# A change to a kernel

A Trainium2 kernel in Tile. Each change is traced through the code before it is run; then its result is given, and at the end why.

## The inputs

From the reference program:

~~~python
D_MODEL = 1024
BATCH = 1
SEQ = 512
DEPTH = 1
SB_HEADS = 8
SB_HEAD_DIM = 64
SB_WIDTH = SB_HEADS * SB_HEAD_DIM
SB_BLOCK = 128
GDN_HEADS = 4
GDN_HEAD_DIM = 128
GDN_WIDTH = GDN_HEADS * GDN_HEAD_DIM
GDN_CHUNK = 64
CONV_K = 4
EPS = 1e-6
SPLIT_SIZES = (3 * SB_WIDTH, SB_WIDTH, 3 * GDN_WIDTH, GDN_WIDTH, GDN_HEADS, GDN_HEADS, D_MODEL, D_MODEL)
N_IN = 3 * SB_WIDTH + SB_WIDTH + 3 * GDN_WIDTH + GDN_WIDTH + 2 * GDN_HEADS + 2 * D_MODEL
DIFF_HEADS = 4
DIFF_HEAD_DIM = 64
DIFF_WIDTH = DIFF_HEADS * 2 * DIFF_HEAD_DIM
FOX_HEADS = 8
FOX_HEAD_DIM = 64
FOX_WIDTH = FOX_HEADS * FOX_HEAD_DIM
MIX_WIDTH = DIFF_WIDTH + FOX_WIDTH
IN_COLS = 3 * DIFF_WIDTH + 3 * FOX_WIDTH + FOX_HEADS
D_FF = 4 * D_MODEL
N_BUCKETS = 32
MAX_DISTANCE = 128
Q_BLOCK = 128
NEG = -1e30
_drawn_inputs = setup_inputs
def setup_inputs(seed=0):
    out = dict(first_inputs(seed))
    for name, value in second_inputs(seed + 1).items():
        if name != "x":
            out[name + "_2"] = value
    return out
def setup_inputs(seed=0):
    import zlib
    import numpy as np
    out = dict(_drawn_inputs(seed))
    spreads = {}
    factors = {'b_f_2': 39.216, 'lam_q1_2': 26.158, 'lam_k1_2': 2.782, 'lam_q2_2': 8.0, 'lam_k2_2': 8.0}
    for name, (base, spread) in spreads.items():
        noise = np.random.default_rng([zlib.crc32(name.encode()), seed]).standard_normal(out[name].shape)
        drawn = base * np.exp(spread * noise) if base else spread * noise
        out[name] = __import__('jax').numpy.asarray(drawn.astype(out[name].dtype))
    for name, factor in factors.items():
        out[name] = (out[name] * factor).astype(out[name].dtype)
    return out
~~~

## The kernel

This version passes the check below. Parts that the changes do not touch are left out, as marked.

~~~python
import math
from contextlib import ExitStack
import concourse.bass as bass
import concourse.tile as tile
from concourse import mybir
from concourse._compat import with_exitstack
F32 = mybir.dt.float32
F32R = mybir.dt.float32r
AF = mybir.ActivationFunctionType
ALU = mybir.AluOpType
P = 128
S = 512
D = 1024
NT = S // P
KD = D // P
# ... lines 16 to 18 left out
HD = 64
HG = 4
HF = 4
N_BUCKETS = 32
# ... lines 23 to 25 left out
class Net:
# ... lines 27 to 46 stand in the diff
        c = lambda n, shape, dt=F32: cp.tile(list(shape), dt, tag=n, name=n)
# ... lines 48 to 65 left out
        nc.vector.tensor_copy(self.ones_r, self.ones)
# ... lines 67 to 73 stand in the diff
        nc.gpsimd.memset(self.eps, EPS)
# ... lines 75 to 97 left out
    def bcast_row(self, ap, n, tag, bufs=1):
        t = self.t(self.cp, [P, n], F32, tag, bufs)
        self.nc.sync.dma_start(out=t, in_=ap.unsqueeze(0).to_broadcast([P, n]))
        return t
    def load_w(self, src, r0, c0, n=256, extra=None, nk=4):
        nc = self.nc
        ne = extra[1] if extra else 0
        rows = slice(r0, r0 + nk * P)
        raw = self.t(self.wp, [P, nk, n + ne], F32, "raw", 3)
        nc.sync.dma_start(
            out=raw[:, :, :n], in_=src[rows, c0:c0 + n].rearrange("(k p) n -> p k n", p=P)
        )
        if extra:
            nc.sync.dma_start(
                out=raw[:, :, n:],
                in_=src[rows, extra[0]:extra[0] + ne].rearrange("(k p) n -> p k n", p=P),
            )
        hi = self.t(self.wp, [P, nk, n + ne], F32R, "whi", 2)
        lo = self.t(self.wp, [P, nk, n + ne], F32R, "wlo", 2)
        nc.scalar.copy(hi, raw)
# ... lines 118 to 124 stand in the diff
        for i, (lh, ll, rh, rl) in enumerate(pairs):
# ... lines 126 to 138 stand in the diff
        ps = self.bank("mm")
# ... lines 140 to 147 stand in the diff
        nc = self.nc
        if scale is None:
            nc.scalar.copy(hi, ps)
            nc.vector.tensor_sub(lo, ps, hi.bitcast(F32))
        else:
            nc.scalar.activation(hi, ps, AF.Copy, scale=scale)
            nc.vector.scalar_tensor_tensor(
                out=lo, in0=ps, scalar=scale, in1=hi.bitcast(F32), op0=ALU.mult, op1=ALU.subtract
            )
    def sigmoid(self, s, x):
        nc = self.nc
        nc.scalar.activation(s, x, AF.Abs)
        nc.scalar.activation(s, s, AF.Exp, scale=-1.0)
# ... lines 161 to 168 stand in the diff
        nc = self.nc
        l = self.small(n)
        nc.scalar.activation(l, ss, AF.Ln, bias=self.eps, scale=1.0 / d)
# ... lines 172 to 178 stand in the diff
        nc.scalar.activation(h, x, AF.Square, accum_out=ss)
# ... lines 180 to 186 stand in the diff
            o = (slice(None), slice(4 * g, 4 * g + 4), slice(t * P, (t + 1) * P))
            self.split_ps(hT[0][o], hT[1][o], ps.rearrange("p (k n) -> p k n", k=4))
    def block1(self):
        nc, tc, a = self.nc, self.tc, self.a
        with ExitStack() as ctx:
# ... lines 192 to 201 stand in the diff
        w_in = a["w_in"][0]
        hT = self.hT
# ... lines 204 to 210 stand in the diff
        dt = self.bcast_row(a["dt_bias"][0], HG, "dt")
        self.gnw = self.bcast_row(a["gdn_norm_w"][0], GD, "gnw")
        self.gate = self.t(lp, [P, NT, S], F32, "s8")
# ... lines 214 to 234 left out
        nc.scalar.activation(l, l, AF.Ln, bias=1.0)
# ... lines 236 to 249 left out
        for which in "kqv":
            c0, ct0, f = dst[which]
            for u in range(2):
                w = self.load_cols(w_in, c0 + 256 * u)
                for j in range(2):
# ... lines 255 to 261 left out
                    acc = f(h)
                    nc.scalar.activation(acc, ps, AF.Copy, scale=tap(3))
                    for i in range(3):
                        nc.vector.scalar_tensor_tensor(
                            out=acc, in0=xp[:, i:i + S], scalar=tap(i), in1=acc,
# ... lines 267 to 286 stand in the diff
                    else:
                        nc.scalar.activation(r, r, AF.Exp, scale=-0.5, bias=self.lnqs)
                    nc.vector.tensor_mul(src, src, r)
    def g_chain(self):
        nc, tc, a, lp = self.nc, self.tc, self.a, self.lp
        N = NT * HG
# ... lines 293 to 299 stand in the diff
        ed = self.t(lp, [P, 3 * N], F32, "ed")
        nc.scalar.activation(ed, ps[:, :3 * N], AF.Exp)
        eg, er, et = ed[:, :N], ed[:, N:2 * N], ed[:, 2 * N:]
        be = self.t(lp, [P, N], F32, "be")
# ... lines 304 to 306 left out
        vb = self.t(lp, [P, NT, HG, P], F32, "s4")
# ... lines 308 to 314 stand in the diff
        M = self.t(lp, [P, NT, HG, P], F32, "s1")
        pitch = P * P + P
# ... lines 317 to 335 stand in the diff
                fill=0.0, base=0, channel_multiplier=1,
            )
            nc.gpsimd.tensor_tensor(out=v4(dec), in0=v4(dec), in1=bcol(self.beta, c), op=ALU.mult)
            nc.gpsimd.affine_select(
                out=v4(decT), in_=v4(decT), pattern=[[0, HG], [1, P]], compare_op=ALU.is_ge,
# ... lines 341 to 347 stand in the diff
                    nc.tensor.matmul(
                        pv[:, e], self.kq[:, h, 0, ck], self.kq[:, h, :, ck], start=True, stop=True
                    )
                hh = slice(2 * hp, 2 * hp + 2)
                nc.vector.tensor_tensor(out=M[:, c, hh], in0=pv[:, :, 0], in1=v4(dec)[:, hh], op=ALU.mult)
                nc.vector.tensor_tensor(out=intra[:, c, hh], in0=pv[:, :, 1], in1=v4(decT)[:, hh], op=ALU.mult)
# ... lines 354 to 360 stand in the diff
            nc.vector.tensor_tensor(out=kdec[:, c], in0=v4(ps), in1=bcol(er, c), op=ALU.mult)
        B = 16
        mb = self.t(lp, [P, B, B], F32, "mb")
        md_ap = md
        src = bass.AP(tensor=md_ap.tensor, offset=md_ap.offset, ap=[[B * P + B, P], [P, B], [1, B]])
# ... lines 366 to 388 left out
            in_=xd.rearrange("(n b) (r j) -> (b r) n j", b=8, j=P),
# ... lines 390 to 410 stand in the diff
                    out=E[:, c], in0=v4(pe), scalar=-1.0, in1=E[:, c], op0=ALU.mult, op1=ALU.add
                )
                nc.vector.scalar_tensor_tensor(
                    out=Dm[:, c], in0=v4(pd), scalar=-1.0, in1=Dm[:, c], op0=ALU.mult, op1=ALU.add
# ... lines 415 to 428 stand in the diff
            nc.scalar.activation(E[:H, c, :, H:], pv, AF.Copy, scale=-1.0)
        on = self.t(lp, [P, NT, HG, P], F32, "s6")
        st = None
        for c in range(NT):
# ... lines 433 to 468 stand in the diff
            if c:
                nc.vector.tensor_add(o, po, oi)
            else:
# ... lines 472 to 478 stand in the diff
            r = self.rstd(ss, HG, GD)
            nc.vector.tensor_tensor(
# ... lines 481 to 510 stand in the diff
            for t in range(NT):
                ps = self.proj_a(w, t, hT, 256)
# ... lines 513 to 548 stand in the diff
            nc.vector.scalar_tensor_tensor(
                out=l[:, :n], in0=z[:, :n], scalar=0.0, in1=l[:, :n], op0=ALU.max, op1=ALU.add
            )
            for kb, o, w in grp:
                m = (kb + 1) * P - q0(kb)
                nc.gpsimd.affine_select(
# ... lines 555 to 567 stand in the diff
            grp = self.SBG[gi]
            z = zs[gi]
            n = sum(w for _, _, w in grp)
            for kb, o, w in grp:
                for j in range(kb, NT):
                    gj, oj, wj = off[j]
                    lhs = self.ntri_r if j == kb else self.nones_r
                    oo = o + q0(j) - q0(kb)
                    for part in sps[gj]:
                        nc.tensor.matmul(
# ... lines 578 to 584 stand in the diff
                nc.gpsimd.affine_select(
# ... lines 586 to 593 stand in the diff
            for kb, o, w in grp:
                for vi, part in ((0, hi), (0, lo), (1, hi)):
                    nmm += 1
                    nc.tensor.matmul(
# ... lines 598 to 607 stand in the diff
        self.sgd = self.t(self.dp, [2, KD // 2, P, 2, S], F32, "sgd")
        for u in range(4):
            for which, c0 in enumerate((4104, 5128)):
# ... lines 611 to 617 stand in the diff
        nc, a, lp = self.nc, self.a, self.lp
# ... lines 619 to 639 left out
        pw = self.bcast_row(a["post_norm_w"][0], D, "nw")
# ... lines 641 to 649 stand in the diff
        ss = self.small(NT * 4, "ss", 2)
        for u in range(4):
            wu = self.load_cols(w, 256 * u)
            for t in range(NT):
                ps = self.bank("mm")
# ... lines 655 to 661 stand in the diff
                nc.vector.tensor_mul(y(t)[:, c], ps[:, :256], pw[:, c])
        for t in range(NT):
            s1 = self.small(1)
            nc.vector.tensor_reduce(out=s1, in_=ss[:, 4 * t:4 * t + 4], axis=mybir.AxisListType.X, op=ALU.add)
            r = self.rstd(s1, 1, D)
            x = self.x[:, t]
            nc.vector.scalar_tensor_tensor(out=x, in0=y(t), scalar=r, in1=x, op0=ALU.mult, op1=ALU.add)
    def block2(self):
        nc, tc, a = self.nc, self.tc, self.a
# ... lines 671 to 677 stand in the diff
                self.norm_T(self.x[:, t], wb, self.hT, t)
            self.tables2()
            self.attn2()
    def new_hT(self):
# ... lines 682 to 693 stand in the diff
        nc.vector.tensor_reduce(out=le, in_=pv, axis=mybir.AxisListType.X, op=ALU.add)
# ... lines 695 to 698 left out
        self.sg = self.t(lp, [P, 1], F32, "sg")
# ... lines 700 to 702 left out
        nc.vector.tensor_scalar(self.mean_r, self.ones, 1.0 / (2 * HD), None, ALU.mult)
        NB = N_BUCKETS
# ... lines 705 to 711 stand in the diff
        nc.sync.dma_start(out=oh, in_=a["onehot"])
        self.bias = self.t(lp, [P, HF, S], F32, "bias")
# ... lines 714 to 720 stand in the diff
# ... lines 721 to 725 left out
    def attn2(self):
        nc, a, lp = self.nc, self.a, self.lp
        w_in = a["w_in_2"][0]
        hT = self.hT
        def values(c0, extra=None):
            v = self.t(lp, [P, 2, NT, S], F32R, "v", 2)
            ex = None
            if extra:
                ex = self.t(lp, [P, NT, extra[1]], F32, "fl")
            for u in range(2):
                w = self.load_cols(w_in, c0 + 256 * u, extra=extra if u == 0 else None)
                n = 256 + (extra[1] if extra and u == 0 else 0)
                for t in range(NT):
                    ps = self.proj_a(w, t, hT, n)
                    c = slice(u * 256, (u + 1) * 256)
                    self.split_ps(v[:, 0, t, c], v[:, 1, t, c], ps[:, :256])
# ... lines 742 to 798 stand in the diff
        )
        nc.scalar.activation(s[:, :n], s[:, :n], AF.Exp, bias=m, scale=-1.0, accum_out=s1)
# ... lines 801 to 807 stand in the diff
# ... lines 808 to 811 left out
    def weighted(self, po, v, vc, hf):
        nc = self.nc
        a = self.aT[hf]
        nk = 2 * hf + 2
        for kb in range(nk):
            for x, (vi, ai) in enumerate(((0, 0), (0, 1), (1, 0))):
                nc.tensor.matmul(
                    po[:, 2 * P * hf:2 * P * (hf + 1)], v[:, vi, kb, vc], a[:, ai, kb],
# ... lines 820 to 826 stand in the diff
            n = (i + 1) * P
            sums = self.small(2)
# ... lines 829 to 836 left out
            nc.vector.scalar_tensor_tensor(
                out=p[0][:, :n], in0=p[0][:, :n], scalar=r[:, 0:1], in1=p[1][:, :n],
                op0=ALU.mult, op1=ALU.add,
            )
# ... lines 841 to 860 stand in the diff
        nc, a, lp = self.nc, self.a, self.lp
        F = 2 * HF
# ... lines 863 to 867 left out
        l = self.small(N, "fz", 4)
        nc.vector.scalar_tensor_tensor(out=l, in0=y, scalar=-1.0, in1=y, op0=ALU.mult, op1=ALU.min)
# ... lines 870 to 876 stand in the diff
# ... lines 877 to 880 left out
# ... lines 881 to 890 stand in the diff
    def fox_head(self, pr, e, qk, fv, mixf):
# ... lines 892 to 903 stand in the diff
                out=d, in_=d, pattern=[[-1, P]], compare_op=ALU.is_ge, fill=NEG, base=0, channel_multiplier=1
            )
            ps = self.scores(qk, pe, i)
            s1 = self.small(1)
            p = self.softmax(ps, fb[:, :n], n, s1)
            r = self.small(1)
            nc.vector.reciprocal(r, s1)
            nc.vector.tensor_scalar(p[:, :n], p[:, :n], r, None, ALU.mult)
# ... lines 912 to 918 stand in the diff
        nc, tc, a = self.nc, self.tc, self.a
        w_up, w_down = a["w_up_2"][0], a["w_down_2"][0]
        KF = w_up.shape[1] // P
# ... lines 922 to 933 stand in the diff
                bank = [None, None]
# ... lines 935 to 938 left out
                for j in range(2):
# ... lines 940 to 943 left out
                    us.append(ut)
            y0 = self.t(lp, [P, NT, S], F32, "y0")
# ... lines 946 to 960 stand in the diff
# ... lines 961 to 963 left out
                        else:
                            pend.append(step)
# ... lines 966 to 974 stand in the diff
                    s1 = self.small(1)
# ... lines 976 to 984 left out
        k, uh, ul, wh, wl = step
# ... lines 986 to 989 left out
    def build(self, upto=2):
        tc, ctx, nc, a = self.tc, self.ctx, self.nc, self.a
        self.cp = ctx.enter_context(tc.tile_pool(name="const", bufs=1))
# ... lines 993 to 1009 stand in the diff
# ... lines 1010 to 1017 left out
    half = N_BUCKETS // 2
# ... lines 1019 to 1047 left out
    shape = arrays["x"].shape
# ... lines 1049 to 1053 left out
~~~

## The check

Each version is built for the chip and then run in the instruction-level simulator with its race detector on. The run must end, and the outputs must be finite and agree with the reference within bounds. A version can fail by a data race, a semaphore race, a deadlock, NaN or inf, wrong values, a read of memory that it has not written, or a refusal by the build. The simulator fills memory that was never written with NaN and refuses most reads of bytes that still belong to an earlier tile. Tile gives a tile its slot at its first write; tiles of one tag take their slots in the order in which the code first writes them, while other ready work may be reordered; a deadlock over slots is found when the kernel is built. The race detector takes semaphore waits and drains, with what follows from them, as order. Queue order serves between TensorE's matmuls and transposes, except in the row-tile case below; on another engine it does not order a compute instruction's write after an earlier compute instruction's read, whatever the distance. It also counts as data races, when nothing orders them, two engines on one PSUM bank and 32-partition quadrant, reads included; two matmuls from different row tiles of one tiling mode into one bank and quadrant; and two Pool instructions in which different Q7 cores both read or both write the same 16 partitions, the cores being counted from each operand's start partition. A wait on an engine's compute instruction covers its earlier compute instructions. Most reads of SBUF or PSUM bytes last written under another tensor's name are refused, padding included.

## Change 1, to the kernel above

~~~diff
--- before.py
+++ after.py
@@ -27,20 +27,22 @@
     def __init__(self, ctx, tc, a, out):
         self.ctx, self.tc, self.nc, self.a, self.out = ctx, tc, tc.nc, a, out
         self.n = 0
-        self.bufs = {"tmp": 5, "tr": 4, "sgt": 2}
     def nm(self, s):
         self.n += 1
         return f"{s}_{self.n}"
     def t(self, pool, shape, dt, tag, bufs=1):
         return pool.tile(list(shape), dt, tag=tag, bufs=bufs, name=self.nm(tag))
-    def tmp(self, n=S, dt=F32, tag=None):
-        if tag is None:
-            tag = "tmp" if dt == F32 else "tr"
+    def tmp(self, tag, n=S, dt=F32):
         return self.t(self.tp, [P, n], dt, tag, self.bufs.get(tag, 1))
-    def small(self, n, tag="sm", bufs=8):
+    def small(self, n, tag="sm", bufs=16):
         return self.t(self.tp, [P, n], F32, tag, bufs)
     def bank(self, tag):
-        return self.t(self.ps, [P, S], F32, tag, {"mm": 2, "b": 6}[tag])
+        return self.t(self.ps, [P, S], F32, tag, self.banks[tag])
+    def psum(self, ctx, **banks):
+        self.banks = banks
+        self.ps = ctx.enter_context(
+            self.tc.tile_pool(name=self.nm("ps"), bufs=1, space=bass.MemoryType.PSUM)
+        )
     def consts(self):
         nc, a = self.nc, self.a
         cp = self.cp
@@ -67,7 +69,7 @@
         self.nones_r = c("nones_r", [P, P], F32R)
         nc.vector.tensor_scalar(self.nones_r, self.ones, -1.0, None, ALU.mult)
         self.ntri_r = c("ntri_r", [P, P], F32R)
-        tr = self.tmp(P)
+        tr = c("tr", [P, P])
         nc.vector.tensor_add(tr, self.gt, self.ident)
         nc.vector.tensor_scalar(self.ntri_r, tr, -1.0, None, ALU.mult)
         self.eps = c("eps", [P, 1])
@@ -118,7 +120,8 @@
         nc.vector.tensor_sub(lo, raw, hi.bitcast(F32))
         return hi, lo
     def load_cols(self, src, c0, rows=D, n=256, extra=None):
-        return [self.load_w(src, r0, c0, n, extra) for r0 in range(0, rows, 512)]
+        nk = 1024 // n
+        return [self.load_w(src, r0, c0, n, extra, nk) for r0 in range(0, rows, nk * P)]
     def mm3(self, ps, pairs, first=True):
         nc = self.nc
         n = len(pairs)
@@ -126,13 +129,19 @@
             nc.tensor.matmul(ps, lh, rh, start=(first and i == 0), stop=False, skip_group_check=not first)
             nc.tensor.matmul(ps, lh, rl, start=False, stop=False, skip_group_check=not first)
             nc.tensor.matmul(ps, ll, rh, start=False, stop=(i == n - 1), skip_group_check=not first)
+    @staticmethod
+    def ktiles(w):
+        b = 0
+        for wh, wl in w:
+            yield b, wh, wl
+            b += wh.shape[1]
     def proj_b(self, w, j, rhs, n0=0, n1=S, ps=None):
         ps = self.bank("mm") if ps is None else ps
         rh, rl = rhs
         c = slice(j * P, (j + 1) * P)
         self.mm3(ps[:, n0:n1], [
-            (w[k // 4][0][:, k % 4, c], w[k // 4][1][:, k % 4, c], rh[:, k, n0:n1], rl[:, k, n0:n1])
-            for k in range(4 * len(w))
+            (wh[:, k, c], wl[:, k, c], rh[:, b + k, n0:n1], rl[:, b + k, n0:n1])
+            for b, wh, wl in self.ktiles(w) for k in range(wh.shape[1])
         ])
         return ps
     def proj_a(self, w, t, lhs, n):
@@ -140,8 +149,8 @@
         lh, ll = lhs
         c = slice(t * P, (t + 1) * P)
         self.mm3(ps[:, :n], [
-            (lh[:, k, c], ll[:, k, c], w[k // 4][0][:, k % 4, :n], w[k // 4][1][:, k % 4, :n])
-            for k in range(4 * len(w))
+            (lh[:, b + k, c], ll[:, b + k, c], wh[:, k, :n], wl[:, k, :n])
+            for b, wh, wl in self.ktiles(w) for k in range(wh.shape[1])
         ])
         return ps
     def split_ps(self, hi, lo, ps, scale=None):
@@ -161,8 +170,8 @@
         nc.scalar.activation(s, s, AF.Ln, bias=1.0)
         nc.vector.scalar_tensor_tensor(out=s, in0=x, scalar=0.0, in1=s, op0=ALU.min, op1=ALU.subtract)
         nc.scalar.activation(s, s, AF.Exp)
-    def silu(self, x):
-        s = self.tmp()
+    def silu(self, x, tag):
+        s = self.tmp(tag)
         self.sigmoid(s, x)
         self.nc.vector.tensor_mul(x, x, s)
     def rstd(self, ss, n, d):
@@ -172,7 +181,7 @@
         r = self.small(n)
         nc.scalar.activation(r, l, AF.Exp, scale=-0.5)
         return r
-    def norm_T(self, x, wb, hT, t):
+    def norm_T(self, x, wb, hT, t, bank="t"):
         nc = self.nc
         h = self.t(self.wp, [P, D], F32, "h", 2)
         ss = self.small(1)
@@ -180,7 +189,7 @@
         r = self.rstd(ss, 1, D)
         nc.vector.scalar_tensor_tensor(out=h, in0=x, scalar=r, in1=wb, op0=ALU.mult, op1=ALU.mult)
         for g in range(2):
-            ps = self.bank("b")
+            ps = self.bank(bank)
             for j in range(4):
                 f = (4 * g + j) * P
                 nc.tensor.transpose(ps[:, j * P:(j + 1) * P], h[:, f:f + P], self.ident)
@@ -192,10 +201,16 @@
             lp = ctx.enter_context(tc.tile_pool(name="l1", bufs=1))
             self.lp = lp
             self.tp = ctx.enter_context(tc.tile_pool(name="l1t", bufs=1))
+            self.psum(ctx, mm=2, t=2, z=3, o=1)
+            self.bufs = {"g": 4, "l": 2, "av": 2, "ah": 2, "al": 2, "gsb": 2, "sgt": 1}
+            wb = self.bcast_row(a["pre_norm_w"][0], D, "nw")
+            self.new_hT()
+            for t in range(NT):
+                self.norm_T(self.x[:, t], wb, self.hT, t)
             self.g_proj()
             self.g_chain()
+            self.merges()
             self.sb()
-            self.merges()
             self.tail1()
     def g_proj(self):
         nc, a, lp = self.nc, self.a, self.lp
@@ -204,7 +219,7 @@
         cw = self.t(lp, [48, P], F32, "cw")
         nc.scalar.dma_start(out=cw, in_=a["conv_w"][0].rearrange("i (c p) -> (i c) p", p=P))
         self.taps = self.t(lp, [P, 48], F32, "taps")
-        ps = self.bank("b")
+        ps = self.bank("t")
         nc.tensor.transpose(ps[:, :48], cw, self.ident[:48, :48])
         nc.vector.tensor_copy(self.taps, ps[:, :48])
         al = self.bcast_row(a["a_log"][0], HG, "al")
@@ -267,20 +282,20 @@
                             op0=ALU.mult, op1=ALU.add,
                         )
             for h in range(HG):
-                self.silu(f(h))
+                self.silu(f(h), "g")
             if which != "v":
                 for h in range(HG):
                     src = f(h)
-                    sq = self.tmp()
+                    sq = self.tmp("g")
                     nc.scalar.activation(sq, src, AF.Square)
-                    hi = self.tmp(dt=F32R)
-                    lo = self.tmp(dt=F32R)
+                    hi = self.tmp("ah", dt=F32R)
+                    lo = self.tmp("al", dt=F32R)
                     nc.gpsimd.tensor_scalar(hi, sq, 1.0, 0.0, ALU.mult, ALU.add)
                     nc.vector.tensor_sub(lo, sq, hi.bitcast(F32))
-                    ps = self.bank("b")
+                    ps = self.bank("t")
                     nc.tensor.matmul(ps, self.ones_r, hi, start=True, stop=False)
                     nc.tensor.matmul(ps, self.ones_r, lo, start=False, stop=True)
-                    r = self.tmp()
+                    r = self.tmp("g")
                     nc.scalar.activation(r, ps, AF.Ln, bias=self.eps)
                     if which == "k":
                         nc.scalar.activation(r, r, AF.Exp, scale=-0.5)
@@ -293,7 +308,7 @@
         v4 = lambda ap: ap.rearrange("p (h d) -> p h d", h=HG)
         bcol = lambda t, c: t[:, c * HG:(c + 1) * HG].unsqueeze(2).to_broadcast([P, HG, P])
         bmask = lambda m: m.unsqueeze(1).to_broadcast([P, HG, P])
-        ps = self.bank("b")
+        ps = self.bank("t")
         nc.tensor.matmul(ps[:, 0:N], self.le, self.g, start=True, stop=True)
         nc.tensor.matmul(ps[:, N:2 * N], self.gt, self.g, start=True, stop=True)
         nc.tensor.matmul(ps[:, 2 * N:3 * N], self.ones, self.g, start=True, stop=True)
@@ -308,7 +323,7 @@
         intra = self.t(lp, [P, NT, HG, P], F32, "s5")
         for c in range(NT):
             ck = slice(c * P, (c + 1) * P)
-            ps = self.bank("b")
+            ps = self.bank("t")
             for h in range(HG):
                 nc.tensor.transpose(ps[:, h * P:(h + 1) * P], self.vT[:, h, ck], self.ident)
             nc.vector.tensor_tensor(out=vb[:, c], in0=v4(ps), in1=bcol(self.beta, c), op=ALU.mult)
@@ -317,19 +332,19 @@
         md = self.t(self.dp, [N, pitch], F32, "md")
         for c in range(NT):
             ck = slice(c * P, (c + 1) * P)
-            gs = self.tmp()
+            gs = self.tmp("g")
             nc.gpsimd.tensor_tensor(
                 out=v4(gs), in0=bmask(self.gt), in1=bcol(self.g, c), op=ALU.mult
             )
-            ps = self.bank("b")
+            ps = self.bank("t")
             nc.tensor.matmul(ps, self.le, gs, start=True, stop=True)
-            dec = self.tmp()
+            dec = self.tmp("g")
             nc.scalar.activation(dec, ps, AF.Exp)
-            ps = self.bank("b")
+            ps = self.bank("t")
             for h in range(HG):
                 hs = slice(h * P, (h + 1) * P)
                 nc.tensor.matmul(ps[:, hs], gs[:, hs], self.le, start=True, stop=True)
-            decT = self.tmp()
+            decT = self.tmp("g")
             nc.scalar.activation(decT, ps, AF.Exp)
             nc.gpsimd.affine_select(
                 out=v4(dec), in_=v4(dec), pattern=[[0, HG], [-1, P]], compare_op=ALU.is_gt,
@@ -341,7 +356,7 @@
                 fill=0.0, base=0, channel_multiplier=-1,
             )
             for hp in range(2):
-                ps = self.bank("b")
+                ps = self.bank("t")
                 pv = ps.rearrange("p (h w d) -> p h w d", h=2, w=2)
                 for e in range(2):
                     h = 2 * hp + e
@@ -354,7 +369,7 @@
             nc.sync.dma_start(
                 out=md[c * HG:(c + 1) * HG, 0:P * P].rearrange("h (i j) -> i h j", j=P), in_=M[:, c]
             )
-            ps = self.bank("b")
+            ps = self.bank("t")
             for h in range(HG):
                 nc.tensor.transpose(ps[:, h * P:(h + 1) * P], self.kq[:, h, 0, ck], self.ident)
             nc.vector.tensor_tensor(out=kbe[:, c], in0=v4(ps), in1=bcol(be, c), op=ALU.mult)
@@ -390,21 +405,21 @@
         )
         E = self.t(lp, [P, NT, HG, P], F32, "s7")
         for c in range(NT):
-            ps = self.bank("b")
+            ps = self.bank("t")
             for h in range(HG):
                 nc.tensor.transpose(ps[:, h * P:(h + 1) * P], Dm[:, c, h], self.ident)
             nc.scalar.copy(E[:, c], v4(ps))
         for s in (16, 32):
             for c in range(NT):
-                ps = self.bank("b")
+                ps = self.bank("t")
                 for h in range(HG):
                     nc.tensor.matmul(ps[:, h * P:(h + 1) * P], M[:, c, h], E[:, c, h], start=True, stop=True)
-                um = self.tmp()
+                um = self.tmp("g")
                 nc.vector.tensor_tensor(out=v4(um), in0=v4(ps), in1=bmask(self.pair[s]), op=ALU.mult)
-                pe = self.bank("b")
+                pe = self.bank("t")
                 for h in range(HG):
                     nc.tensor.matmul(pe[:, h * P:(h + 1) * P], Dm[:, c, h], um[:, h * P:(h + 1) * P], start=True, stop=True)
-                pd = self.bank("b")
+                pd = self.bank("t")
                 for h in range(HG):
                     nc.tensor.matmul(pd[:, h * P:(h + 1) * P], um[:, h * P:(h + 1) * P], Dm[:, c, h], start=True, stop=True)
                 nc.vector.scalar_tensor_tensor(
@@ -415,14 +430,14 @@
                 )
         H = P // 2
         for c in range(NT):
-            ps = self.bank("b")
+            ps = self.bank("t")
             pv = ps[:H, :HG * H].rearrange("p (h d) -> p h d", h=HG)
             for h in range(HG):
                 nc.tensor.matmul(pv[:, h], M[H:, c, h, :H], E[H:, c, h, H:], start=True, stop=True)
-            um = self.tmp()
+            um = self.tmp("g")
             uv = um[:H, :HG * H].rearrange("p (h d) -> p h d", h=HG)
             nc.scalar.copy(uv, pv)
-            ps = self.bank("b")
+            ps = self.bank("t")
             pv = ps[:H, :HG * H].rearrange("p (h d) -> p h d", h=HG)
             for h in range(HG):
                 nc.tensor.matmul(pv[:, h], Dm[:H, c, h, :H], uv[:, h], start=True, stop=True)
@@ -433,36 +448,36 @@
             ck = slice(c * P, (c + 1) * P)
             hs = [slice(h * P, (h + 1) * P) for h in range(HG)]
             if c:
-                ps = self.bank("b")
+                ps = self.bank("t")
                 for h in range(HG):
                     nc.tensor.matmul(ps[:, hs[h]], kbe[:, c, h], E[:, c, h], start=True, stop=True)
-                nwT = self.tmp()
+                nwT = self.tmp("g")
                 nc.scalar.activation(nwT, ps, AF.Copy, scale=-1.0)
-            pv = self.bank("b")
+            pv = self.bank("t")
             for h in range(HG):
                 nc.tensor.matmul(pv[:, hs[h]], E[:, c, h], vb[:, c, h], start=True, stop=(c == 0))
                 if c:
                     nc.tensor.matmul(pv[:, hs[h]], nwT[:, hs[h]], st[:, hs[h]], start=False, stop=True)
-            vn = self.tmp()
+            vn = self.tmp("g")
             nc.scalar.copy(vn, pv)
             if c:
-                po = self.bank("b")
+                po = self.bank("o")
                 for h in range(HG):
                     nc.tensor.matmul(po[:, hs[h]], self.kq[:, h, 1, ck], st[:, hs[h]], start=True, stop=True)
-                oi = self.tmp()
+                oi = self.tmp("g")
                 nc.vector.tensor_tensor(out=v4(oi), in0=v4(po), in1=bcol(eg, c), op=ALU.mult)
             if c < NT - 1:
-                pst = self.bank("b")
+                pst = self.bank("t")
                 for h in range(HG):
                     nc.tensor.matmul(pst[:, hs[h]], kdec[:, c, h], vn[:, hs[h]], start=True, stop=True)
                 ns = self.t(self.wp, [P, S], F32, "h", 2)
                 if c:
-                    sd = self.tmp()
+                    sd = self.tmp("g")
                     nc.vector.tensor_tensor(out=v4(sd), in0=v4(st), in1=bcol(et, c), op=ALU.mult)
                     nc.vector.tensor_add(ns, pst, sd)
                 else:
                     nc.vector.tensor_copy(ns, pst)
-            po = self.bank("b")
+            po = self.bank("o")
             for h in range(HG):
                 nc.tensor.matmul(po[:, hs[h]], intra[:, c, h], vn[:, hs[h]], start=True, stop=True)
             o = on[:, c].rearrange("p h d -> p (h d)")
@@ -472,7 +487,7 @@
                 nc.vector.tensor_copy(o, po)
             if c < NT - 1:
                 st = ns
-            sq = self.tmp()
+            sq = self.tmp("g")
             nc.gpsimd.tensor_tensor(out=sq, in0=o, in1=o, op=ALU.mult)
             ss = self.small(HG)
             nc.vector.tensor_reduce(out=ss, in_=v4(sq), axis=mybir.AxisListType.X, op=ALU.add)
@@ -481,30 +496,30 @@
                 out=on[:, c], in0=on[:, c], in1=r.unsqueeze(2).to_broadcast([P, HG, P]), op=ALU.mult
             )
         for c in range(NT):
-            self.silu(self.gate[:, c])
+            self.silu(self.gate[:, c], "g")
         self.oT = (self.t(lp, [P, HG, S], F32R, "s7"), self.t(lp, [P, HG, S], F32R, "s1"))
         for c in range(NT):
             o = on[:, c]
             gw = self.gate[:, c].rearrange("p (h d) -> p h d", h=HG)
             nc.gpsimd.tensor_tensor(out=gw, in0=gw, in1=bmask(self.gnw), op=ALU.mult)
             nc.vector.tensor_mul(o, o, gw)
-            ps = self.bank("b")
+            ps = self.bank("t")
             for h in range(HG):
                 nc.tensor.transpose(ps[:, h * P:(h + 1) * P], o[:, h], self.ident)
             ck = slice(c * P, (c + 1) * P)
             self.split_ps(self.oT[0][:, :, ck], self.oT[1][:, :, ck], v4(ps))
+    def qk_tile(self, pool, tag, bufs, w_in, cq, ck):
+        qk = self.t(pool, [P, 4, S], F32R, tag, bufs)
+        for i, (c0, scale) in enumerate(((ck, None), (cq, HD ** -0.5))):
+            w = self.load_cols(w_in, c0, n=P)
+            ps = self.proj_b(w, 0, self.hT)
+            b = 2 * (1 - i)
+            self.split_ps(qk[:, b], qk[:, b + 1], ps, scale)
+        return qk
     def sb(self):
         nc, a, lp = self.nc, self.a, self.lp
         w_in = a["w_in"][0]
         hT = self.hT
-        self.gsb = self.t(lp, [P, HG, S], F32, "s9")
-        for u in range(2):
-            w = self.load_cols(w_in, 1536 + 256 * u)
-            for j in range(2):
-                ps = self.proj_b(w, j, hT)
-                nc.vector.tensor_copy(self.gsb[:, 2 * u + j], ps)
-        for c in range(HG):
-            self.silu(self.gsb[:, c])
         v = self.t(self.big, [P, 2, NT, S], F32R, "xr")
         for u in range(2):
             w = self.load_cols(w_in, 1024 + 256 * u)
@@ -513,36 +528,36 @@
                 c = slice(u * 256, (u + 1) * 256)
                 self.split_ps(v[:, 0, t, c], v[:, 1, t, c], ps[:, :256])
         self.osb = (self.t(lp, [P, HG, S], F32R, "s5"), self.t(lp, [P, HG, S], F32R, "s8"))
-        for u in range(2):
-            qk = [self.t(lp, [P, 4, S], F32R, f"s{3 + j}") for j in range(2)]
-            for i, c0 in enumerate((512, 0)):
-                w = self.load_cols(w_in, c0 + 256 * u)
-                for j in range(2):
-                    ps = self.proj_b(w, j, hT)
-                    b = 2 * (1 - i)
-                    if i == 0:
-                        self.split_ps(qk[j][:, 2], qk[j][:, 3], ps)
-                    else:
-                        self.split_ps(qk[j][:, 0], qk[j][:, 1], ps, scale=HD ** -0.5)
-            for j in range(2):
-                for e in range(2):
-                    self.sb_head(2 * u + j, e, qk[j], v)
+        def prep(p):
+            qk = self.qk_tile(lp, f"s{3 + p % 2}", 1, w_in, P * p, 512 + P * p)
+            w = self.load_cols(w_in, 1536 + P * p, n=P)
+            ps = self.proj_b(w, 0, hT)
+            g = self.tmp("gsb")
+            self.sigmoid(g, ps)
+            nc.vector.tensor_mul(g, g, ps)
+            return qk, g
+        pairs = [prep(0), prep(1)]
+        for p in range(HG):
+            for e in range(2):
+                self.sb_head(p, e, *pairs[p], v)
+            if p + 2 < HG:
+                pairs.append(prep(p + 2))
     SBG = (((3, 0, 256), (2, 256, 256)), ((1, 0, 384),), ((0, 0, 512),))
-    def sb_head(self, p, e, qk, v):
+    def sb_head(self, p, e, qk, gate, v):
         nc, lp = self.nc, self.lp
         pe = slice(e * HD, (e + 1) * HD)
         q0 = lambda kb: min(kb, 2) * P
         off = {}
         zs, sps = [], []
         for gi, grp in enumerate(self.SBG):
-            z = self.bank("b")
+            z = self.bank("z")
             n = sum(w for _, _, w in grp)
             for kb, o, w in grp:
                 off[kb] = (gi, o, w)
                 kc = slice(kb * P, (kb + 1) * P)
                 qc = slice(q0(kb), S)
                 self.mm3(z[:, o:o + w], [(qk[pe, 2, kc], qk[pe, 3, kc], qk[pe, 0, qc], qk[pe, 1, qc])], first=(o == 0))
-            l = self.tmp()
+            l = self.tmp("l")
             nc.scalar.activation(l[:, :n], z[:, :n], AF.Abs)
             nc.scalar.activation(l[:, :n], l[:, :n], AF.Exp, scale=-1.0)
             nc.scalar.activation(l[:, :n], l[:, :n], AF.Ln, bias=1.0)
@@ -555,13 +570,13 @@
                     out=l[:, o:o + m], in_=l[:, o:o + m], pattern=[[1, m]], compare_op=ALU.is_gt,
                     fill=0.0, base=q0(kb) - kb * P, channel_multiplier=-1,
                 )
-            hi = self.tmp(n, F32R, tag=f"sph{gi}")
-            lo = self.tmp(n, F32R, tag=f"spl{gi}")
+            hi = self.tmp(f"sph{gi}", n, F32R)
+            lo = self.tmp(f"spl{gi}", n, F32R)
             nc.gpsimd.tensor_scalar(hi, l[:, :n], 1.0, 0.0, ALU.mult, ALU.add)
             nc.vector.tensor_sub(lo, l[:, :n], hi.bitcast(F32))
             zs.append(z)
             sps.append((hi, lo))
-        ps = self.bank("b")
+        ps = self.bank("o")
         order = (2, 1, 0)
         nmm = 0
         for gi in order:
@@ -578,7 +593,7 @@
                             z[:, oo:oo + wj], lhs, part[:, oj:oj + wj], start=False,
                             stop=(j == NT - 1 and part is sps[gj][1]), skip_group_check=True,
                         )
-            av = self.tmp()
+            av = self.tmp("av")
             nc.scalar.activation(av[:, :n], z[:, :n], AF.Exp)
             for kb, o, w in grp:
                 m = (kb + 1) * P - q0(kb)
@@ -586,8 +601,8 @@
                     out=av[:, o:o + m], in_=av[:, o:o + m], pattern=[[1, m]], compare_op=ALU.is_gt,
                     fill=0.0, base=q0(kb) - kb * P, channel_multiplier=-1,
                 )
-            hi = self.tmp(n, F32R)
-            lo = self.tmp(n, F32R)
+            hi = self.tmp("ah", n, F32R)
+            lo = self.tmp("al", n, F32R)
             nc.gpsimd.tensor_scalar(hi, av[:, :n], 1.0, 0.0, ALU.mult, ALU.add)
             nc.vector.tensor_sub(lo, av[:, :n], hi.bitcast(F32))
             vc = slice(p * P, (p + 1) * P)
@@ -598,10 +613,10 @@
                         ps[:, q0(kb):], v[:, vi, kb, vc], part[:, o:o + w], start=(nmm == 1),
                         stop=(nmm == 12), skip_group_check=True,
                     )
-        o = self.tmp()
-        nc.vector.tensor_mul(o[pe, :], ps[pe, :], self.gsb[pe, p])
-        nc.scalar.copy(self.osb[0][pe, p], o[pe, :])
-        nc.vector.tensor_sub(self.osb[1][pe, p], o[pe, :], self.osb[0][pe, p].bitcast(F32))
+        o = gate[pe]
+        nc.vector.tensor_mul(o, o, ps[pe])
+        nc.scalar.copy(self.osb[0][pe, p], o)
+        nc.vector.tensor_sub(self.osb[1][pe, p], o, self.osb[0][pe, p].bitcast(F32))
     def merges(self):
         nc, a = self.nc, self.a
         w_in = a["w_in"][0]
@@ -611,7 +626,7 @@
                 w = self.load_cols(w_in, c0 + 256 * u)
                 for j in range(2):
                     ps = self.proj_b(w, j, self.hT)
-                    s = self.tmp(tag="sgt")
+                    s = self.tmp("sgt")
                     self.sigmoid(s, ps)
                     nc.sync.dma_start(out=self.sgd[which, u, :, j], in_=s)
     def tail1(self):
@@ -641,9 +656,9 @@
         self.out_proj(
             a["w_out"][0],
             lambda k, t: (mg[k // 4][0][:, k % 4, t * P:(t + 1) * P], mg[k // 4][1][:, k % 4, t * P:(t + 1) * P]),
-            pw, (("s5", 1), ("s8", 1)),
-        )
-    def out_proj(self, w, lhs, pw, ytags):
+            pw, (("s5", 1), ("s8", 1)), "l",
+        )
+    def out_proj(self, w, lhs, pw, ytags, sqtag):
         nc = self.nc
         yt = [self.t(self.lp, [P, 2, D], F32, tag, bufs) for tag, bufs in ytags]
         y = lambda t: yt[t // 2][:, t % 2]
@@ -655,7 +670,7 @@
                 self.mm3(ps[:, :256], [
                     (*lhs(k, t), wu[k // 4][0][:, k % 4], wu[k // 4][1][:, k % 4]) for k in range(KD)
                 ])
-                sq = self.tmp(256)
+                sq = self.tmp(sqtag, 256)
                 i = t * 4 + u
                 nc.scalar.activation(sq, ps[:, :256], AF.Square, accum_out=ss[:, i:i + 1])
                 c = slice(256 * u, 256 * (u + 1))
@@ -671,7 +686,8 @@
         with ExitStack() as ctx:
             self.lp = ctx.enter_context(tc.tile_pool(name="l2", bufs=1))
             self.tp = ctx.enter_context(tc.tile_pool(name="l2t", bufs=1))
-            self.bufs = {"tmp": 6, "tr": 2}
+            self.psum(ctx, mm=2, z=2, t=2, o=2)
+            self.bufs = {"s": 6}
             wb = self.bcast_row(a["ln_attn_pre_2"][0], D, "nw")
             self.new_hT()
             for t in range(NT):
@@ -682,12 +698,12 @@
         self.hT = (self.t(self.big, [P, KD, S], F32R, "hTh"), self.t(self.big, [P, KD, S], F32R, "hTl"))
     def tables2(self):
         nc, a, lp = self.nc, self.a, self.lp
-        lv = self.tmp(4 * HD)
+        lv = self.tmp("s", 4 * HD)
         lq = lv.rearrange("p (w v d) -> p w v d", w=2, v=2)
         for v, names in enumerate((("lam_q1_2", "lam_q2_2"), ("lam_k1_2", "lam_k2_2"))):
             for w, name in enumerate(names):
                 nc.sync.dma_start(out=lq[:, w, v], in_=a[name][0].unsqueeze(0).to_broadcast([P, HD]))
-        pr = self.tmp(2 * HD)
+        pr = self.tmp("s", 2 * HD)
         pv = pr.rearrange("p (w d) -> p w d", w=2)
         nc.vector.tensor_mul(pv, lq[:, :, 0], lq[:, :, 1])
         le = self.small(2)
@@ -705,7 +721,7 @@
         rb = self.t(lp, [NB + 1, HF], F32, "rb")
         nc.sync.dma_start(out=rb[:NB], in_=a["rel_bias_2"])
         nc.gpsimd.memset(rb[NB:], NEG)
-        rw = self.t(self.tp, [NB + 1, HF, P], F32, "tmp", 6)
+        rw = self.t(self.tp, [NB + 1, HF, P], F32, "s", 6)
         nc.vector.tensor_copy(rw, rb.unsqueeze(2).to_broadcast([NB + 1, HF, P]))
         W = S + P
         oh = self.t(self.wp, [NB + 1, W], F32, "h", 2)
@@ -714,7 +730,7 @@
         for h in range(HF):
             r = self.t(self.wp, [P, W], F32, "h", 2)
             for c0, c1 in ((0, S), (S, W)):
-                ps = self.bank("b")
+                ps = self.bank("t")
                 nc.tensor.matmul(ps[:, :c1 - c0], rw[:, h], oh[:, c0:c1], start=True, stop=True)
                 nc.scalar.copy(r[:, c0:c1], ps[:, :c1 - c0])
             rd = self.t(self.dp, [P, W], F32, f"rd{h}")
@@ -742,57 +758,56 @@
                     if n > 256:
                         nc.vector.tensor_copy(ex[:, t], ps[:, 256:n])
             return v, ex
-        def qk_unit(cq, ck, u):
-            qk = [self.t(lp, [P, 4, S], F32R, "qk", 2) for j in range(2)]
-            for i, c0 in enumerate((ck, cq)):
-                w = self.load_cols(w_in, c0 + 256 * u)
-                for j in range(2):
-                    ps = self.proj_b(w, j, hT)
-                    if i == 0:
-                        self.split_ps(qk[j][:, 2], qk[j][:, 3], ps)
-                    else:
-                        self.split_ps(qk[j][:, 0], qk[j][:, 1], ps, scale=HD ** -0.5)
-            return qk
         self.aT = []
         for hf in range(2):
             t = self.t(lp, [P, 2, 2 * hf + 2, 2 * P], F32R, f"aT{hf}")
-            z = self.tmp(P)
+            z = self.tmp("s", P)
             nc.gpsimd.memset(z, 0.0)
             for w in range(2):
                 nc.vector.tensor_copy(t[:, w, 2 * hf + 1, 0:P], z)
             self.aT.append(t)
         mixd = self.t(lp, [P, 2, HF, S], F32R, "mixd")
         dv, _ = values(2 * S)
-        for u in range(2):
-            qk = qk_unit(0, S, u)
-            for j in range(2):
-                self.diff_head(2 * u + j, qk[j], dv, mixd)
-        fv, fl = values(5 * S, extra=(6 * S, 2 * HF))
-        self.fox_cum(fl)
-        mixf = None
-        for u in range(2):
-            qk = qk_unit(3 * S, 4 * S, u)
-            if mixf is None:
-                mixf = self.t(lp, [P, 2, HF, S], F32R, "v", 2)
-            for j in range(2):
-                for e in range(2):
-                    self.fox_head(2 * u + j, e, qk[j], fv, mixf)
+        qk = lambda c0, p: self.qk_tile(lp, "qk", 3, w_in, c0 + P * p, c0 + S + P * p)
+        tiles = [qk(0, 0), qk(0, 1), qk(0, 2)]
+        done = None
+        for h in range(HF):
+            po = self.diff_head(h, tiles[h], dv)
+            if done:
+                self.diff_norm(*done, mixd)
+            done = (h, po)
+            if h == 0:
+                tiles.append(qk(0, 3))
+            if h == 1:
+                fv, fl = values(5 * S, extra=(6 * S, 2 * HF))
+            if h == 2:
+                tiles = tiles[:4] + [qk(3 * S, 0)]
+                self.fox_cum(fl)
+            if h == 3:
+                tiles.append(qk(3 * S, 1))
+                self.diff_norm(*done, mixd)
+        mixf = self.t(lp, [P, 2, HF, S], F32R, "v", 2)
+        for p in range(HF):
+            for e in range(2):
+                self.fox_head(p, e, tiles[4 + p], fv, mixf)
+            if p + 2 < HF:
+                tiles.append(qk(3 * S, p + 2))
         pw = self.bcast_row(a["ln_attn_post_2"][0], D, "nw")
         mix = lambda k: (mixd if k < 4 else mixf)
         self.out_proj(
             a["w_out_2"][0],
             lambda k, t: tuple(mix(k)[:, w, k % 4, t * P:(t + 1) * P] for w in range(2)),
-            pw, (("qk", 2), ("qk", 2)),
+            pw, (("qk", 3), ("qk", 3)), "s",
         )
     def scores(self, qk, pe, i):
-        ps = self.bank("b")
+        ps = self.bank("z")
         n = max(2 * P, (i + 1) * P)
         qc = slice(i * P, (i + 1) * P)
         self.mm3(ps[:, :n], [(qk[pe, 0, qc], qk[pe, 1, qc], qk[pe, 2, :n], qk[pe, 3, :n])])
         return ps
     def softmax(self, ps, bias, n, s1):
         nc = self.nc
-        s = self.tmp()
+        s = self.tmp("s")
         m = self.small(1)
         nc.vector.tensor_tensor_reduce(
             s[:, :n], ps[:, :n], bias, -1.0, 3.0e38, ALU.add, ALU.min, m
@@ -801,7 +816,7 @@
         return s
     def transposed(self, p, i):
         nc = self.nc
-        ps = self.bank("b")
+        ps = self.bank("t")
         for kb in range(i + 1):
             c = slice(kb * P, (kb + 1) * P)
             nc.tensor.transpose(ps[:, c], p[:, c], self.ident)
@@ -820,7 +835,7 @@
                     start=(hf == 0 and kb == 0 and x == 0), stop=(kb == nk - 1 and x == 2),
                     skip_group_check=True,
                 )
-    def diff_head(self, h, qk, dv, mixd):
+    def diff_head(self, h, qk, dv):
         nc = self.nc
         po = None
         for i in range(NT):
@@ -841,20 +856,26 @@
             self.transposed(p[0], i)
             if i % 2:
                 if po is None:
-                    po = self.bank("b")
+                    po = self.bank("o")
                 self.weighted(po, dv, slice(h * P, (h + 1) * P), i // 2)
-        sq = self.tmp()
+        return po
+    def diff_norm(self, h, po, mixd):
+        nc = self.nc
+        t = self.t(self.wp, [P, 2, S], F32, "h", 2)
+        r, od = t[:, 0], t[:, 1]
+        sq = r
         nc.scalar.activation(sq, po, AF.Square)
-        hi, lo = self.tmp(dt=F32R), self.tmp(dt=F32R)
+        nc.vector.tensor_copy(od, po)
+        t = self.t(self.wp, [P, 2, S], F32R, "h", 2)
+        hi, lo = t[:, 0], t[:, 1]
         nc.scalar.copy(hi, sq)
         nc.vector.tensor_sub(lo, sq, hi.bitcast(F32))
-        ps = self.bank("b")
+        ps = self.bank("o")
         nc.tensor.matmul(ps, self.mean_r, hi, start=True, stop=False)
         nc.tensor.matmul(ps, self.mean_r, lo, start=False, stop=True)
-        r = self.tmp()
         nc.scalar.activation(r, ps, AF.Ln, bias=self.eps)
         nc.scalar.activation(r, r, AF.Exp, scale=-0.5)
-        nc.vector.scalar_tensor_tensor(out=r, in0=po, scalar=self.sg, in1=r, op0=ALU.mult, op1=ALU.mult)
+        nc.vector.scalar_tensor_tensor(out=r, in0=od, scalar=self.sg, in1=r, op0=ALU.mult, op1=ALU.mult)
         nc.scalar.copy(mixd[:, 0, h], r)
         nc.vector.tensor_sub(mixd[:, 1, h], r, mixd[:, 0, h].bitcast(F32))
     def fox_cum(self, fl):
@@ -870,7 +891,7 @@
         nc.scalar.activation(l, l, AF.Exp)
         nc.scalar.activation(l, l, AF.Ln, bias=1.0)
         nc.vector.scalar_tensor_tensor(out=l, in0=y, scalar=0.0, in1=l, op0=ALU.min, op1=ALU.subtract)
-        ps = self.bank("b")
+        ps = self.bank("t")
         nc.tensor.matmul(ps[:, :N], self.le, l, start=True, stop=True)
         nc.tensor.matmul(ps[:, N:2 * N], self.ones, l, start=True, stop=True)
         tot = self.small(N, "fz", 4)
@@ -881,10 +902,10 @@
         nc.vector.tensor_copy(cum[:, :F], ps[:, :F])
         nc.vector.tensor_add(cum[:, F:], ps[:, F:N], tot[:, :N - F])
         self.cum = v3(cum)
-        ps = self.bank("b")
+        ps = self.bank("t")
         for c in range(NT):
             nc.tensor.transpose(ps[:F, c * P:(c + 1) * P], self.cum[:, c], self.ident)
-        row = self.t(self.tp, [F, S], F32, "tmp", 6)
+        row = self.t(self.tp, [F, S], F32, "s", 6)
         nc.scalar.activation(row, ps[:F], AF.Copy, scale=-1.0)
         self.rowd = self.t(self.dp, [F, S], F32, "rowd")
         nc.sync.dma_start(out=self.rowd, in_=row)
@@ -892,12 +913,13 @@
         nc = self.nc
         pe = slice(e * HD, (e + 1) * HD)
         h = 2 * pr + e
-        nck = self.t(self.tp, [P, S], F32, "nck", 2)
+        nck = self.t(self.wp, [P, S], F32, "h", 2)
         nc.sync.dma_start(out=nck, in_=self.rowd[h].unsqueeze(0).to_broadcast([P, S]))
         po = None
+        fbs = self.t(self.lp, [P, NT, S], F32, "bias")
         for i in range(NT):
             n = (i + 1) * P
-            fb = self.tmp()
+            fb = fbs[:, i]
             nc.scalar.activation(fb[:, :n], nck[:, :n], AF.Identity, bias=self.cum[:, i, h:h + 1])
             d = fb[:, n - P:n]
             nc.gpsimd.affine_select(
@@ -912,7 +934,7 @@
             self.transposed(p, i)
             if i % 2:
                 if po is None:
-                    po = self.bank("b")
+                    po = self.bank("o")
                 self.weighted(po, fv, slice(pr * P, (pr + 1) * P), i // 2)
         self.split_ps(mixf[pe, 0, pr], mixf[pe, 1, pr], po[pe, :])
     def mlp(self):
@@ -922,12 +944,13 @@
         with ExitStack() as ctx:
             lp = ctx.enter_context(tc.tile_pool(name="l3", bufs=1))
             self.lp = self.tp = lp
-            self.bufs = {"tmp": 4, "uh": 5, "ul": 5}
+            self.psum(ctx, mm=4, o=4)
+            self.bufs = {"s": 4, "uh": 5, "ul": 5}
             wb = self.bcast_row(a["ln_mlp_pre_2"][0], D, "nw")
             pw = self.bcast_row(a["ln_mlp_post_2"][0], D, "nw")
             self.new_hT()
             for t in range(NT):
-                self.norm_T(self.x[:, t], wb, self.hT, t)
+                self.norm_T(self.x[:, t], wb, self.hT, t, "o")
             us = []
             for u in range(KF // 2):
                 w = self.load_cols(w_up, 256 * u)
@@ -946,15 +969,15 @@
             ss = self.small(2 * NT, "ss", 2)
             H = D // 2
             for half in range(2):
-                acc = [self.bank(b) for b in (("b", "b", "b", "b") if half == 0 else ("b", "b", "mm", "mm"))]
+                acc = [self.bank(b) for b in (("o",) * 4 if half == 0 else ("mm",) * 4)]
                 hc = slice(half * H, (half + 1) * H)
                 last = KF - 4 if half else KF
                 pend = []
                 for k2 in range(0, KF, 2):
                     wh, wl = self.load_w(w_down, k2 * P, half * H, n=H, nk=2)
                     for k in (k2, k2 + 1):
-                        uh = self.tmp(dt=F32R, tag="uh")
-                        ul = self.tmp(dt=F32R, tag="ul")
+                        uh = self.tmp("uh", dt=F32R)
+                        ul = self.tmp("ul", dt=F32R)
                         nc.scalar.copy(uh, us[k])
                         nc.vector.tensor_sub(ul, us[k], uh.bitcast(F32))
                         step = (k, uh, ul, wh[:, k - k2], wl[:, k - k2])
@@ -966,9 +989,9 @@
                 for t in range(NT):
                     for step in pend:
                         self.down(acc[t], step, t, KF)
-                    sq = self.tmp()
+                    sq = self.tmp("s")
                     nc.scalar.activation(sq, acc[t], AF.Square, accum_out=ss[:, 2 * t + half:2 * t + half + 1])
-                    y = y0[:, t] if half == 0 else self.tmp()
+                    y = y0[:, t] if half == 0 else self.tmp("s")
                     nc.vector.tensor_mul(y, acc[t], pw[:, hc])
                     if half == 0:
                         continue
@@ -993,17 +1016,13 @@
         self.wp = ctx.enter_context(tc.tile_pool(name="w", bufs=1))
         self.big = ctx.enter_context(tc.tile_pool(name="big", bufs=1))
         self.tp = self.wp
-        self.ps = ctx.enter_context(tc.tile_pool(name="ps", bufs=1, space=bass.MemoryType.PSUM))
         self.dp = ctx.enter_context(tc.tile_pool(name="dram", bufs=1, space=bass.MemoryType.DRAM))
         nc.scalar.preload_act_table_set("natural_log_exp_and_others")
         x = self.t(self.big, [P, NT, D], F32, "xr")
         for t in range(NT):
             nc.sync.dma_start(out=x[:, t], in_=a["x"][0, t * P:(t + 1) * P, :])
         self.consts()
-        wb = self.bcast_row(a["pre_norm_w"][0], D, "nw")
-        self.hT = (self.t(self.big, [P, KD, S], F32R, "hTh"), self.t(self.big, [P, KD, S], F32R, "hTl"))
-        for t in range(NT):
-            self.norm_T(x[:, t], wb, self.hT, t)
+        self.x = x
         self.block1()
         if upto == 1:
             for t in range(NT):
~~~

### Trace

1. Inventory in diff order.
- `tmp` takes its tag first; `small` goes from 8 to 16 slots; `bank` reads `self.banks`; new `psum` opens a PSUM pool per block.
- `tr` moves to the const pool.
- `load_cols` sets `nk = 1024 // n`; `ktiles` feeds `proj_b` and `proj_a`.
- `silu` and `norm_T` gain tag and bank arguments.
- `block1`: banks mm 2, t 2, z 3, o 1; first norm and `new_hT` move in; `merges` precedes `sb`.
- `g_proj`, `g_chain`: tags g, ah, al; banks t, o.
- `qk_tile` is new; `sb` is pipelined by `prep`, tags `s3`/`s4`, gate in `gsb`; `s9` goes.
- `out_proj` takes a square tag.
- `block2`: mm 2, z 2, t 2, o 2; `s` 6; `qk` 3; `diff_norm` split off and delayed; `nck` in `h`; `fbs` in `bias`.
- `mlp`: mm 4, o 4. `build`: one PSUM pool removed, `self.x = x`.

2. PSUM count. Block 1 is 2+2+3+1 = 8, block 2 is 2+2+2+2 = 8, mlp is 4+4 = 8. The Trainium skill gives 8 banks of 2 KiB, and each tile [128, 512] fp32 is one bank. Each pool is entered in its block's `ExitStack`, so it closes before the next opens. Every printed `bank(...)` name exists in its block: `norm_T` in mlp passes `"o"`, since mlp has no t. Whether an unseen line of `consts` takes a bank is not printed.

3. Weights. With n=256, nk=4 and rows 0 and 512, as before. With n=P=128, nk=8 and one load [128, 8, 128], 4 KiB. `ktiles` yields b=0 then 4 for n=256, b=0 alone for n=128, so `rh[:, b + k]` covers k=0..7 exactly. `out_proj` still indexes `wu[k // 4][0][:, k % 4]` on n=256 loads, which are two of four. Positional order `n, extra, nk` matches `load_w`.

4. `g_chain` with t=2: can ps, pe, pd jam? `ps` is released by `um`, `pe` takes the other slot, `pd` takes that of `ps`; pe's reader needs only pe and E. No cycle. In the state loop at c=1: nwT, vn, oi, sd take four g slots, and sq needs a fifth. nwT is last read by the `pv` matmul, which needs nothing later, so its slot frees. The single o bank: the first `po` is read into `oi` before the second `po` is written. For `dec`, three live g tiles of four.

5. First norm. `self.x` is set before `block1`; `hT` is written before `g_proj` reads it. x's slot `xr` goes to `self.kq` in `g_proj`, whose first write follows the last norm read in code. The later reload of x lies in left-out lines of `tail1`, unchanged.

6. `sb`. For pair p, k columns are 512+128p and q columns 128p, gate 1536+128p: the old 256u+128j with p=2u+j. `qk_tile` puts k at 2,3 and scaled q at 0,1, as `mm3` in `sb_head` reads them. Slots: prep(0) s3, prep(1) s4; after both heads of pair 0, prep(2) takes s3 and the first `gsb` slot; prep(3) after pair 1 takes s4 and the second. Each waits only on earlier heads. `sb_head(p, e, *pairs[p], v)` unpacks qk, gate, v in signature order.

7. Gate arithmetic. `self.sigmoid(g, ps)` then `tensor_mul(g, g, ps)` has one PSUM input. `o = gate[pe]`, `tensor_mul(o, o, ps[pe])` works in place, same start partition, and half e is touched once. The result then goes to `osb`. Value equals the old product.

8. z=3, o=1 in `sb_head`: three z per head, released by Exp in order 2, 1, 0; the next head's z waits on that. Heads e=0 and e=1 use different row tiles (K=64). Could two such matmuls meet in one bank? A slot is handed on only after its reader, which itself waited for the matmuls, so a semaphore stands between them.

9. `merges` earlier: it needs only `hT`, and writes `sgd` before `tail1`. One `sgt` slot merely serialises the stores.

10. Attention slots. `qk` 3: tiles 0,1,2; after head 0, tile 3 takes tile 0's slot; after head 2, fox 0 takes a freed one; after head 3, fox 1; then `tiles[4 + p]` with p=0..3, tiles 6 and 7 appended after p=0 and p=1. Each index exists when used. `v` 2: dv, fv, then mixf, first written in `fox_head`, after all reads of dv.

11. `diff_norm`: o=2, with po(0) and po(1) held, and then `ps = self.bank("o")`. Does that third tile deadlock? po(0) is last read by `nc.vector.tensor_copy(od, po)`, before `ps` is written; the final product uses `od`. The slot frees. Then head 2's po takes the slot of `ps` after its Ln. At the end done=(3, po) is normalised under h == 3. Closed.

12. Same function: ACT's Square and DVE's copy both read po. The skill says reads by two engines of one bank collide. Tile serialises same-bank pairs of two engines, so no race. `sq = r`: Ln rewrites r only after `ps`, which depends on `lo` and `hi`, the only readers. Two `h` tiles fit its two slots, 4 KiB each.

13. Fox. `fbs` reuses `bias`, both 8 KiB; `self.bias`'s last readers, the diff heads, precede it in code. Only `fb[:, :n]` is written and only that is read. A single slot makes head h+1 wait on head h, nothing more. `rowd` and `cum` are written at h == 2, before any `fox_head`. `nck` is one `h` tile per head.

14. Space. Block 1 scratch was 5+4+2 = 11 tiles of 2 KiB plus `s9` 8 KiB = 30 KiB; now g 4, l 2, av 2, ah 2, al 2, gsb 2, sgt 1 = 15 tiles = 30 KiB. Block 2: 6+2+2 tiles and qk 16 KiB = 36; now 6 tiles and 24 = 36. The small tag's eight further slots are few bytes, while `wp` loses five 512 B `tmp` slots and its own smalls; const gains 512 B. Growth is nil.

15. Mlp: half 0 holds four o banks, half 1 four mm banks; the up projections' mm tiles are read out earlier. `uh` 5 with four pending steps is as before.

16. Weighing: no fault stands. The riskiest new access is the third o tile in `diff_norm` while two accumulators live; the copy into `od` closes it. Second is `fbs` on the bias slot, closed by code order. The forecast is a pass, with residual risk in unprinted lines.

Verdict before the run: it passes the check (chance of passing: 88 in 100).

### Result

The version passed the check.

## Why change 1 passed

A near version deadlocked:

~~~text
DeadlockException: Deadlock detected!
Tile nw_1444_7983 (needed by I-7984, InstDMACopy from kernel.py::102) is waiting for a slot of tag 'nw' of pool 'const' (bufs=1); all of that tag's slots are held by nw_1371_7445.
Tile o_1003_5715 (needed by I-5716, InstMatmult from kernel.py::872) is waiting for a slot of tag 'o' of pool 'ps_811' (bufs=2); all of that tag's slots are held by o_936_5438, o_982_5634.
Tile h_1063_6100 (needed by I-6101, InstActivation from kernel.py::866) is waiting for a slot of tag 'h' of pool 'w' (bufs=2); all of that tag's slots are held by h_1001_5710, h_1002_5712.
[cut]
~~~

From that version to this one:

~~~diff
--- before.py
+++ after.py
@@ -863,6 +863,8 @@
         nc = self.nc
         t = self.t(self.wp, [P, 2, S], F32, "h", 2)
-        sq, r = t[:, 0], t[:, 1]
+        r, od = t[:, 0], t[:, 1]
+        sq = r
         nc.scalar.activation(sq, po, AF.Square)
+        nc.vector.tensor_copy(od, po)
         t = self.t(self.wp, [P, 2, S], F32R, "h", 2)
         hi, lo = t[:, 0], t[:, 1]
@@ -874,5 +876,5 @@
         nc.scalar.activation(r, ps, AF.Ln, bias=self.eps)
         nc.scalar.activation(r, r, AF.Exp, scale=-0.5)
-        nc.vector.scalar_tensor_tensor(out=r, in0=po, scalar=self.sg, in1=r, op0=ALU.mult, op1=ALU.mult)
+        nc.vector.scalar_tensor_tensor(out=r, in0=od, scalar=self.sg, in1=r, op0=ALU.mult, op1=ALU.mult)
         nc.scalar.copy(mixd[:, 0, h], r)
         nc.vector.tensor_sub(mixd[:, 1, h], r, mixd[:, 0, h].bitcast(F32))
~~~

The tightest place is the third `o` tile inside `diff_norm`. Block 2 opens with `o=2`, and each trip runs `po = self.diff_head(h, tiles[h], dv)` before `self.diff_norm(*done, mixd)`. Both slots are therefore full, with the finished head's `po` and the next head's, when `ps = self.bank("o")` is first written.

Here the finished `po` has only two readers in `diff_norm`, the Square and `nc.vector.tensor_copy(od, po)`. Neither depends on `ps`, so the slot frees and the first `mean_r` matmul takes it.

In the near version the last reader was the `scalar_tensor_tensor` with `in0=po`. It needs `r`, which comes from Ln of `ps`, and `ps` waits for a slot. The other holder is released only by the next `diff_norm`, queued behind.

The message shows this: `o_1003_5715`, needed by an `InstMatmult` at `kernel.py::872`, finds both slots held by `o_936_5438` and `o_982_5634`. Counted from the hunk's header, 872 is the first matmul on `self.mean_r`. The `h` wait at 866 is a later Square, whose two slots the stalled call keeps. The `nw` wait is likely downstream.

The deciding rule, a slot frees only after its tile's last access, here a read, is Tile's, and the message bears it out.

On a chip. No chip run of this version is shown, and a pass in the simulator leaves that open.

The trace in hindsight. The forecast was right. Step 11 decided it: it asked whether the third tile deadlocks and closed it with the `od` copy, which the near version's run confirms as the needed line. Step 12 adds that `sq = r` is safe, since only `hi` and `lo` read it before Ln.

Recounted: PSUM 2+2+3+1, 2+2+2+2 and 4+4 all give 8; block 1 scratch is 15 tiles, 30 KiB, against 22 + 8; block 2 is 36 KiB before and after.

Step 2 left open whether unseen `consts` lines take a bank; the pass settles that. Step 5's reload of x and step 15's early read-out of the up projections rest partly on left-out lines.

To carry over. When a change delays a stage so that two iterations' accumulators are live in a two-slot tag, list the last reader of each before the stage's own tile of that tag is written. If a last reader needs that new tile and the other holder is released only behind it, the build deadlocks; copying the value out first avoids that.
